# A change to a kernel

A Trainium2 kernel in raw Bass. Each change is traced through the code before it is run; then its result is given, and at the end why.

## The inputs

From the reference program:

~~~python
D_MODEL = 1024
BATCH = 1
SEQ = 256
DEPTH = 2
N_EVEN = (DEPTH + 1) // 2
N_ODD = DEPTH // 2
DIFF_HEADS = 4
DIFF_QK_DIM = 64
DIFF_V_DIM = 2 * DIFF_QK_DIM
ATTN_Q_BLOCK = 128
MOBA_HEADS = 4
MOBA_HEAD_DIM = 128
MOBA_BLOCK = 256
MOBA_TOPK = 3
MOBA_Q_CHUNK = 64
DIFF_QK_W = DIFF_HEADS * 2 * DIFF_QK_DIM
DIFF_V_W = DIFF_HEADS * DIFF_V_DIM
MOBA_W = MOBA_HEADS * MOBA_HEAD_DIM
HY_IN_W = 2 * DIFF_QK_W + DIFF_V_W + 3 * MOBA_W
HY_MIX_W = DIFF_V_W + MOBA_W
GLA_HEADS = 4
GLA_K_W = D_MODEL // 2
GLA_V_W = D_MODEL
GLA_DK = GLA_K_W // GLA_HEADS
GLA_DV = GLA_V_W // GLA_HEADS
GLA_GATE_RANK = 16
GLA_GATE_NORM = 16.0
GLA_CHUNK = 64
GLA_IN_W = 2 * GLA_K_W + 2 * GLA_V_W + GLA_GATE_RANK
D_FF = 4 * D_MODEL
ROPE_THETA = 10000.0
LN_EPS = 1e-5
RMS_EPS = 1e-5
DEEPNORM_ALPHA = (2 * DEPTH) ** 0.25
DEEPNORM_BETA = (8 * DEPTH) ** -0.25
N_MIXERS = 2
N_ATTN_LAYERS = (DEPTH + 1) // 2
N_POOL_LAYERS = DEPTH // 2
GRID_W = 64
EPS = 1e-6
HEAD_DIM = 64
N_KV_HEADS = 4
def setup_inputs(seed=0):
    out = dict(first_inputs(seed))
    for name, value in second_inputs(seed + 1).items():
        if name != "x":
            out[name + "_2"] = value
    return out
def setup_inputs(seed=0):
    import zlib
    import numpy as np
    out = dict(_drawn_inputs(seed))
    spreads = {}
    factors = {'diff_subln': 8.0,
     'gla_b_gate': 8.0,
     'gla_norm': 8.0,
     'attn_norm_2': 3.687,
     'attn_q_gain_2': 8.0,
     'attn_k_gain_2': 7.687,
     'xattn_norm_2': 7.551,
     'mem_norm_2': 5.282,
     'ffn_conv_b_2': 2.941}
    for name, (base, spread) in spreads.items():
        noise = np.random.default_rng([zlib.crc32(name.encode()), seed]).standard_normal(out[name].shape)
        drawn = base * np.exp(spread * noise) if base else spread * noise
        out[name] = jnp.asarray(drawn.astype(out[name].dtype))
    for name, factor in factors.items():
        out[name] = (out[name] * factor).astype(out[name].dtype)
    return out
~~~

## The kernel

This version passes the check below. Parts that the changes do not touch are left out, as marked.

~~~python
from contextlib import ExitStack
import numpy as np
import concourse.bass as bass
from concourse import mybir
from concourse.alu_op_type import AluOpType as ALU
ACT = mybir.ActivationFunctionType
AX = mybir.AxisListType.X
F32 = mybir.dt.float32
F32R = mybir.dt.float32r
BF16 = mybir.dt.bfloat16
U8 = mybir.dt.uint8
P = 128
D = 1024
T = 256
TT = T // P
KT = D // P
D_FF = 4096
D_FF2 = 2816
DEPTH = 2
ALPHA = (2 * DEPTH) ** 0.25
EPS_LN = 1e-5
# ... lines 22 to 25 left out
SLAB = 2048
RING = 4
RAWS = 2
LOOKAHEAD = 3
CH = 512
GLA_COLS = 3088
SQ_GROUPS = D_FF // 256
# ... lines 33 to 39 left out
C_TRI = C_MASK + P
C_ROPE_D = C_TRI + P
C_ROPE_M = C_ROPE_D + 4 * 64
C_ROPE_X = C_ROPE_M + 4 * 128
# ... lines 44 to 50 stand in the diff
XA_P, XA_PT, XA_K, XA_V = 0, 1024, 5632, 7680
PO_M, PO_W = 0, 2048
A_ALL = 9728
class Stage:
    slabs = frees = readies = 0
    def __init__(self, n, evacs, readies=0):
        self.s0, self.f0, self.r0 = Stage.slabs, Stage.frees, Stage.readies
# ... lines 58 to 60 left out
def plan():
    Stage.slabs = Stage.frees = Stage.readies = 0
    st = {}
    st["hy_in"] = Stage(12, 12, 6)
    st["hy_out"] = Stage(4, 0, 2)
    st["ffn0"] = Stage(2 * SQ_GROUPS, SQ_GROUPS)
    st["gla"] = Stage(13, 5 + 8, 4)
    st["gla_out"] = Stage(4, 0, 2)
    st["ffn1"] = Stage(2 * SQ_GROUPS, SQ_GROUPS)
# ... lines 70 to 78 left out
NORMS = ["hy_heads", "ln_mix0", "ln_ffn0", "gla_heads", "ln_mix1", "mem0", "ln_ffn1", "attn", "qk_k", "qk_q0", "qk_q1",
         "xattn0", "ffn0", "mem1", "pool", "xattn1", "ffn1", "final"]
PREPS = ["hy_in", "hy_out", "ffn0", "gla", "gla_out", "ffn1", "mem0", "qkv", "wo", "xq0", "xo0", "conv0", "mem1", "xq1", "xo1", "conv1"]
XNS = ["hy_heads", "gla_heads", "attn", "qk_heads", "xattn0", "x_heads0", "ffn0", "pool", "xattn1", "x_heads1", "ffn1", "final"]
XS = ["mix0", "ffn0", "mix1", "ffn1", "wo", "xo0", "conv0", "pool", "xo1", "conv1"]
QKV_COLS = [D, 0, CH]
# ... lines 85 to 89 left out
def norm_count(name, t=TT - 1):
    return 2 * NORMS.index(name) + t + 1
def at(i, step, k):
    return k if i is None else i * step + k
def build(nc, d):
    st, S = plan()
    out = d["out"]
    with ExitStack() as ctx:
        def sb(name, shape, dt=F32):
            return ctx.enter_context(nc.sbuf_tensor(name, shape, dt))
        def sem(name):
            return ctx.enter_context(nc.semaphore(name))
        raw = sb("raw", [P, RAWS, SLAB])
        wh = sb("wh", [P, RING, SLAB], F32R)
        wl = sb("wl", [P, RING, SLAB], F32R)
        xh = sb("xh", [P, KT, T], F32R)
        xl = sb("xl", [P, KT, T], F32R)
        hh = sb("hh", [P, 2, 2, T], F32R)
        hl = sb("hl", [P, 2, 2, T], F32R)
        X = sb("X", [P, TT, D])
        xn = sb("xn", [P, TT, D])
        arena = sb("arena", [P, A_ALL])
        qk = sb("qk", [P, 16, T])
        gains = sb("gains", [P, 4, D])
        con = sb("con", [P, C_ALL])
        lvmask = sb("lvmask", [P, 8 * P], U8)
        zero_bf = sb("zero_bf", [P, CH], BF16)
        bfc = sb("bfc", [P, 2 * P], BF16)
        lam = sb("lam", [P, 4])
        subln = sb("subln", [P, P])
        qkg = sb("qkg", [P, 2, 64])
        ropeg = sb("ropeg", [P, 4, TT, 64])
        glag = sb("glag", [P, T])
        cw = sb("cw", [P, 2, 4, 2 * FT2])
        var = sb("var", [P, TT, 20])
        rstd = sb("rstd", [P, TT, 20])
# ... lines 126 to 131 stand in the diff
        rr = sb("rr", [P, TT, 24])
        qsc = sb("qsc", [P, TT, 2, 16])
        one_row = sb("one_row", [1, P])
        ps = [ctx.enter_context(nc.psum_tensor(f"ps{i}", [P, CH], F32)) for i in range(8)]
# ... lines 136 to 143 left out
        def ar(col, *dims):
            n = int(np.prod(dims))
            v = arena[:, col:col + n]
            if len(dims) == 2:
                v = v.rearrange("p (a b) -> p a b", b=dims[1])
            elif len(dims) == 3:
                v = v.rearrange("p (a b c) -> p a b c", b=dims[1], c=dims[2])
            return v
        xflat = xn[:, :, :].rearrange("p t d -> p (t d)")
# ... lines 153 to 157 left out
        kd = xn[:, 0, :].rearrange("p (t n) -> p t n", t=TT)
# ... lines 159 to 165 left out
        def bank2(b):
            return ps[b][:, :].rearrange("p (a t) -> p a t", t=T)
        def bank4(b):
            return ps[b][:, :].rearrange("p (a t) -> p a t", t=P)
# ... lines 170 to 173 left out
        def slab_dn(buf, slot):
            return buf[:, slot, :].rearrange("p (k n) -> p k n", n=D)
# ... lines 176 to 180 left out
        slab_used = sem("slab_used")
# ... lines 182 to 191 left out
        cw_done = sem("cw_done")
        gain_loaded = [sem(f"gain_loaded{i}") for i in range(4)]
        pool_init = sem("pool_init")
        pool_order = sem("pool_order")
# ... lines 196 to 201 stand in the diff
        lam_sum = sem("lam_sum")
        lam_exp = sem("lam_exp")
        rope_done = sem("rope_done")
        blk_T = sem("blk_T")
# ... lines 206 to 221 left out
        hid_lo = sem("hid_lo")
# ... lines 223 to 225 left out
        ff_first = sem("ff_first")
# ... lines 227 to 286 left out
        def _(sp):
# ... lines 288 to 300 left out
            def ffn(s0, w1, w2):
# ... lines 302 to 323 left out
            sp.dma_start(X[:, :, :], d["x"][0].rearrange("(t p) d -> p t d", p=P)).then_inc(x_loaded, 16)
# ... lines 325 to 353 left out
            for t in range(TT):
                sp.wait_ge(xn_ready, xn_count("final", t))
                sp.dma_start(out[0, t * P:(t + 1) * P, :], xn[:, t, :]).then_inc(out_done, 16)
            sp.wait_ge(out_done, 16 * TT)
        @block.gpsimd
        def _(pool):
            def gain(k):
                nc.gpsimd.dma_start(gains[:, k % 4, :], d[GAINS[k]].partition_broadcast(P))\
                    .then_inc(gain_loaded[k % 4], 16)
# ... lines 363 to 365 left out
            def step(ins):
                order[0] += 1
                ins.then_inc(pool_order, 1)
                pool.wait_ge(pool_order, order[0])
            def norm(name, nh, scale, eps, ln=False, col=0):
                for t in range(TT):
                    pool.wait_ge(var_ready, norm_count(name, t))
                    dst = rstd[:, t, col:col + nh]
                    src = mv[:, t, 1:2] if ln else var[:, t, col:col + nh]
                    step(nc.gpsimd.tensor_scalar(dst, src, scale, eps, ALU.mult, ALU.add))
                    nc.gpsimd.tensor_tensor(dst, dst, mhalf[:, 0:nh], ALU.pow).then_inc(rstd_ready, 1)
# ... lines 377 to 398 left out
            for k in range(4):
                gain(k)
            pool.wait_ge(pool_init, 3)
            norm("hy_heads", 4, 1.0 / 128, EPS_RMS1)
            norm("ln_mix0", 1, 1.0, EPS_LN, ln=True)
            pool.wait_ge(x_ready, x_count("mix0"))
            gain(4), gain(5)
            step(nc.gpsimd.memset(wup, 0.0))
# ... lines 407 to 413 stand in the diff
            for lv in range(1, len(LEVELS) + 2):
                s = (LEVELS + [P])[lv - 1]
                b2, e2 = two(ar(GL_B, 4, T), s), two(gE[:, lv % 2], s)
                mid = b2[:, :, 0, s - 1:s].to_broadcast([P, 4 * T // (2 * s), s])
# ... lines 418 to 423 left out
            norm("gla_heads", 4, 1.0 / 256, EPS_RMS1)
            pool.wait_ge(xn_ready, xn_count("gla_heads"))
            key_zeros("gqa", range(0, 8, 2))
            load_mem()
            norm("ln_mix1", 1, 1.0, EPS_LN, ln=True)
            pool.wait_ge(x_ready, x_count("mix1"))
            gain(8), gain(9)
# ... lines 431 to 437 stand in the diff
            pool.wait_ge(xn_ready, xn_count("attn"))
            gain(13)
            for name, (h0, nh) in zip(("qk_k", "qk_q0", "qk_q1"), QK_HEADS):
                norm(name, nh, 1.0 / 64, EPS_RMS2, col=h0)
            norm("xattn0", 1, 1.0 / D, EPS_RMS2)
            pool.wait_ge(xn_ready, xn_count("xattn0"))
            gain(14)
            pool.wait_ge(xn_ready, xn_count("x_heads0"))
            load_mem()
            norm("ffn0", 1, 1.0 / D, EPS_RMS2)
            pool.wait_ge(xn_ready, xn_count("ffn0"))
            gain(15)
            norm("mem1", 1, 1.0 / D, EPS_RMS2)
            pool.wait_ge(mem_normed, 2 * TT)
            gain(16)
            pool.wait_ge(hid_lo, 2 * SQ_GROUPS + CV_GROUPS)
            nc.gpsimd.dma_start(ar(PO_M, TT, 4 * T), d["c_pool"].rearrange("(t p) n -> p t n", p=P)).then_inc(pool_loaded, 16)
            nc.gpsimd.dma_start(ar(PO_W, 8, T), d["pool_w"].rearrange("g (k p) n -> p (g k) n", p=P)).then_inc(pool_loaded, 16)
            norm("pool", 1, 1.0 / D, EPS_RMS2)
            pool.wait_ge(xn_ready, xn_count("pool"))
            gain(17)
            for name in ("xattn1", "ffn1", "final"):
                norm(name, 1, 1.0 / D, EPS_RMS2)
        @block.scalar
        def _(act):
            order = [0]
            def step(ins):
                order[0] += 1
                ins.then_inc(act_order, 1)
                act.wait_ge(act_order, order[0])
            def split(s, i=None, dstep=0):
# ... lines 469 to 471 left out
                if s >= RING:
                    act.wait_ge(slab_used, at(i, dstep, s - RING + 1))
                nc.scalar.activation(wh[:, s % RING, :], raw[:, s % RAWS, :], ACT.Copy).then_inc(wh_ready, 1)
            def prep(name, base=0, ts=range(TT)):
                for t in ts:
# ... lines 477 to 480 left out
            def copy_a(stage, k, dst, i=None, nstep=0, base=0):
                s = stage.s0 + k[1]
                act.wait_ge(bank_ready, at(i, nstep, stage.r0 + k[0] + 1))
                nc.scalar.activation(dst(0), ps[base + 2 * (k[0] % 2)][:, :], ACT.Copy).then_inc(bank_free, 1)
                act.wait_ge(slab_used, at(i, 2 * nstep, s + 2))
                nc.scalar.activation(dst(1), ps[base + 2 * (k[0] % 2) + 1][:, :], ACT.Copy).then_inc(bank_free, 1)
            def copy_b(stage, j, dst, scale=1.0, base=0):
                act.wait_ge(slab_used, stage.s0 + j + 1)
                nc.scalar.activation(dst, bank2(base + j % 4), ACT.Copy, scale=scale).then_inc(bank_free, 1)
            def splits(stage, a, b):
                for j in range(a, b):
                    split(stage.s0 + j + LOOKAHEAD)
            def rms_stats(src, w, v, ts=range(TT)):
# ... lines 494 to 499 stand in the diff
                for f in range(0, len(fills), 2):
                    kind, n = fills[f]
                    act.wait_ge(blk_T, base + f + 1)
                    if kind:
                        for a in range(2):
                            kp = key_pairs(kind, n + a * (2 if kind == "gqa" else 1))
                            for u in range(2):
                                hs = slice(64 * u, 64 * u + 64)
# ... lines 508 to 511 left out
            def softmax(pairs, q0):
                def copy_pT(q):
# ... lines 514 to 520 left out
                    nc.scalar.activation(ar(HY_PT, 2, CH)[:, q % 2, 0:w], ps[ring(kind) + q % 2][:, 0:w], ACT.Copy).then_inc(wT_copied, 1)
                for q, (kind, t, j) in enumerate(pairs, q0):
# ... lines 523 to 528 left out
                    for u in range(2):
                        ins = nc.scalar.activation(ar(pa, 2, 2, T)[:, q % 2, u, 0:w], bank2((q - q0) % ring(kind))[:, u, 0:w], ACT.Exp,
                                                   bias=nb[:, t, c + u:c + u + 1],
                                                   scale=qsc[:, t, 0, c + u:c + u + 1] if kind == "gqa" else SCALE[kind],
                                                   accum_out=rs[:, t, c + u:c + u + 1])
# ... lines 534 to 536 left out
            def ffn(name, base):
                stage = st[name]
                s0 = stage.s0
                r, h = ar(SQ_R, 2, CH), ar(SQ_H, 2, CH)
                def group(g, i=None):
                    up = s0 + 2 * g - 1 if g else s0
                    act.wait_ge(slab_used, at(i, 4, up + 1))
                    nc.scalar.activation(r[:, g % 2, :], ps[g % 2][:, :], ACT.Relu).then_inc(bank_free, 1)
                    act.wait_ge(hid_sq, at(i, 2, base + g + 1))
                    nc.scalar.activation(hh[:, g % 2, :, :].rearrange("p k t -> p (k t)"), h[:, g % 2, :], ACT.Copy).then_inc(hid_hi, 1)
                split(s0 + LOOKAHEAD)
                group(0)
                with act.Fori(0, (SQ_GROUPS - 2) // 2) as i:
                    for g in (1, 2):
                        split(s0 + 2 * g - 1 + LOOKAHEAD, i, 4)
# ... lines 552 to 560 stand in the diff
                cg, cv, sg, h = ar(CV_G, 2, 2, T), ar(CV_V, 2, 2, T), ar(CV_S, 2, CH), ar(CV_H, 2, CH)
                def mid(bank, dst, ft, i):
                    for a in range(2):
                        f = at(i, 8, ft + a)
                        ins = nc.scalar.activation(dst[:, a, :], bank2(bank)[:, a, :], ACT.Identity,
                                                   scale=cw[:, l, 1, bass.ds(f, 1)], bias=cw[:, l, 3, bass.ds(f, 1)])
                    ins.then_inc(conv_mid, 1)
                def group(g, i=None):
# ... lines 569 to 571 left out
                    act.wait_ge(slab_used, at(i, 12, up + 1))
# ... lines 573 to 576 left out
                    act.wait_ge(slab_used, at(i, 12, up + 2))
# ... lines 578 to 581 left out
                    nc.scalar.activation(hh[:, g % 2, :, :].rearrange("p k t -> p (k t)"), h[:, g % 2, :], ACT.Copy).then_inc(hid_hi, 1)
# ... lines 583 to 602 left out
            nc.scalar.activation(cw[:, :, :, :].rearrange("p l a j -> p (l a j)"), ps[7][:, 0:16 * FT2], ACT.Copy).then_inc(cw_done, 1)
# ... lines 604 to 608 left out
            for t in range(TT):
                act.wait_ge(pv_done, Q_HY + 6 * t + 4)
                nc.scalar.activation(ar(HY_SQ, TT, CH)[:, t, :], ps[out_bank("diff", t, 0)][:, :], ACT.Square).then_inc(sq_done, 1)
            prep("hy_out")
            splits(st["hy_out"], 1, 3)
# ... lines 614 to 620 stand in the diff
            nc.scalar.activation(hlow, bank2(2)[:, 1, :], ACT.Copy).then_inc(bank_free, 1)
            def qk_copy(j):
                splits(g, 1 + j, 2 + j)
                act.wait_ge(slab_used, g.s0 + 2 + j)
# ... lines 625 to 627 left out
            for t in range(TT):
                act.wait_ge(z_ready, t + 1)
                step(nc.scalar.activation(gTmp[:, t, :], ps[4 + t][:, :], ACT.Abs))
                step(nc.scalar.activation(gTmp[:, t, :], gTmp[:, t, :], ACT.Exp, scale=-1.0))
                nc.scalar.activation(gTmp[:, t, :], gTmp[:, t, :], ACT.Ln, bias=1.0).then_inc(ln_done, 1)
# ... lines 633 to 654 left out
            for t in range(TT):
                rv = ar(A_NAT, TT, 2048)[:, t, D:2 * D]
# ... lines 657 to 661 left out
            for t in range(TT):
                act.wait_ge(go_ready, t + 1)
                for hp in range(2):
                    ins = nc.scalar.activation(xn[:, t, hp * CH:(hp + 1) * CH], ps[t + 2 * hp][:, :], ACT.Square)
# ... lines 666 to 668 left out
            prep("ffn1")
            splits(st["gla_out"], 3, 4)
            rms_stats(mem, mem_loaded, lambda t: 16)
            ffn("ffn1", SQ_GROUPS)
            def splits_stats(stage, x):
                rms_stats(X, x_ready, x_at(x), (0,))
                splits(stage, 1, 3)
                rms_stats(X, x_ready, x_at(x), (1,))
            def keys(l, j):
                copy_b(st[f"mem{l}"], j, xk[:, 2 * j:2 * j + 2, :])
            def mem_values(l, c, base):
# ... lines 680 to 685 stand in the diff
                keys(0, j)
                splits(g, j + 1, j + 2)
            splits(g, 5, 6)
            mem_values(0, 0, 0)
# ... lines 690 to 694 left out
            for c, (h0, nh) in enumerate(QK_HEADS):
                splits(g, 2 * c, 2 * c + 2)
                copy_a(g, (c, 2 * c), lambda t: nat[:, t, QKV_COLS[c]:QKV_COLS[c] + CH], base=4)
                for t in range(TT):
                    e = 2 * c + t
                    act.wait_ge(bank_free, g.f0 + 4 + e + 1)
                    if e >= 2:
                        act.wait_ge(var_ready, norm_count("qk_k", 0) + e - 2)
                    nc.scalar.activation(ar(QK_SQ, 2, CH)[:, e % 2, 0:64 * nh], nat[:, t, 64 * h0:64 * (h0 + nh)], ACT.Square).then_inc(sq_done, 1)
# ... lines 704 to 708 left out
            for l in range(2):
# ... lines 710 to 724 left out
                conv(f"conv{l}", l, 2 * SQ_GROUPS + CV_GROUPS * l, 0)
# ... lines 726 to 745 left out
        def _(dve):
            order = [0]
            def step(ins):
                order[0] += 1
                ins.then_inc(dve_order, 1)
            def sync():
                dve.wait_ge(dve_order, order[0])
            def split(s, i=None, dstep=0):
# ... lines 754 to 756 left out
                nc.vector.tensor_tensor(wl[:, s % RING, :], raw[:, s % RAWS, :], wh[:, s % RING, :].bitcast(F32), ALU.subtract)\
                    .then_inc(wl_ready, 1)
            def splits(stage, a, b):
                for j in range(a, b):
                    split(stage.s0 + j + LOOKAHEAD)
            def prep(name, base=0, ts=range(TT)):
                for t in ts:
                    for half in range(2):
                        dve.wait_ge(xh_done, 4 * PREPS.index(name) + 2 * t + half + 1)
                        part = slice(4 * half, 4 * half + 4), slice(t * P, (t + 1) * P)
                        nc.vector.tensor_tensor(xl[:, part[0], part[1]], bank4(base + t + 2 * half), xh[:, part[0], part[1]].bitcast(F32),
                                                ALU.subtract).then_inc(bank_free, 1)
            def gain(name):
                k = GK[name]
                dve.wait_ge(gain_loaded[k % 4], 16 * (k // 4 + 1))
                return gains[:, k % 4, :]
            def ln_part(c, t, wait_ct, base=0):
                cs = slice(c * CH, (c + 1) * CH)
                wait_ct(c, t)
                step(nc.vector.scalar_tensor_tensor(X[:, t, cs], X[:, t, cs], ALPHA, ps[base + 2 * c + t][:, :], ALU.mult, ALU.add))
                sync()
                step(nc.vector.bn_stats(bst[:, t, c, :], X[:, t, cs]))
                if c == 1:
                    sync()
                    nc.vector.bn_aggr(mv[:, t, :], bst[:, t, :, :].rearrange("p c s -> p (c s)")).then_inc(var_ready, 1)
            def ln_center(kind, l, t):
                gg = gain(f"ln_{kind}_g{l}")
                dve.wait_ge(var_ready, norm_count(f"ln_{kind}{l}", t))
                step(nc.vector.scalar_tensor_tensor(X[:, t, :], X[:, t, :], mv[:, t, 0:1], gg, ALU.subtract, ALU.mult))
            def ln_scale(kind, l, t):
                bb = gain(f"ln_{kind}_b{l}")
                sync()
                dve.wait_ge(rstd_ready, norm_count(f"ln_{kind}{l}", t))
                nc.vector.scalar_tensor_tensor(X[:, t, :], X[:, t, :], rstd[:, t, 0:1], bb, ALU.mult, ALU.add).then_inc(x_ready, 1)
            def ln_mix(l, stage):
                w = wait_a(stage)
                ln_part(0, 0, w), ln_part(1, 0, w)
                ln_center("mix", l, 0), ln_scale("mix", l, 0)
                splits(stage, 1, 2)
                ln_part(0, 1, w)
# ... lines 797 to 811 stand in the diff
                        dve.wait_ge(bank_ready, stage.r0 + c + 1)
                    else:
                        dve.wait_ge(slab_used, stage.s0 + 2 * c + 2)
                return w
            def wait_ffn(s_end, f):
                def w(c, t):
                    if t == 0:
                        dve.wait_ge(ff_first, f + 1)
                    else:
                        dve.wait_ge(slab_used, s_end)
                return w
            def residual(c, t, wait_ct, base=0):
                cs = slice(c * CH, (c + 1) * CH)
                wait_ct(c, t)
                ins = nc.vector.tensor_tensor(X[:, t, cs], ps[base + 2 * c + t][:, :], X[:, t, cs], ALU.add)
                if c == 1:
                    ins.then_inc(x_ready, 1)
            def residual_rms(stage, name, gain_name):
# ... lines 830 to 832 left out
                rms_apply(name, gain_name, ts=(0,))
# ... lines 834 to 836 left out
                rms_apply(name, gain_name, ts=(1,))
            def rms_apply(name, gain_name, src=X, dst=xn, done=xn_ready, ts=range(TT)):
                gg = gain(gain_name)
                for t in ts:
                    dve.wait_ge(rstd_ready, norm_count(name, t))
                    nc.vector.scalar_tensor_tensor(dst[:, t, :], src[:, t, :], rstd[:, t, 0:1], gg, ALU.mult, ALU.mult).then_inc(done, 1)
            def blocks(base, fills, bank=4):
                for f in range(1, len(fills), 2):
                    kind, n = fills[f]
                    dve.wait_ge(blk_T, base + f + 1)
                    if kind:
                        for a in range(2):
                            kp = key_pairs(kind, n + a * (2 if kind == "gqa" else 1))
                            for u in range(2):
                                hs = slice(64 * u, 64 * u + 64)
# ... lines 852 to 855 left out
            def softmax(pairs, q0, after):
                def post(q):
                    kind, t, j = pairs[q - q0]
                    w = width(kind, t)
                    if kind == "diff":
# ... lines 861 to 867 left out
                        nc.vector.scalar_tensor_tensor(p[:, 0, 0:w], p[:, 0, 0:w], rr[:, t, c:c + 1], p[:, 1, 0:w],
                                                       ALU.mult, ALU.subtract).then_inc(diff_w, 1)
                    else:
# ... lines 871 to 873 left out
                        nc.vector.tensor_copy(ar(pbuf(kind)[1], 2, CH)[:, q % 2, 0:2 * w], ps[ring(kind) + q % 2][:, 0:2 * w]).then_inc(pT_copied, 1)
                for q, (kind, t, j) in enumerate(pairs, q0):
# ... lines 876 to 880 left out
                    if kind == "gqa":
                        ins = nc.vector.tensor_tensor(nb[:, t, c:c + 2], mx[:, t, c:c + 2], qsc[:, t, 1, c:c + 2], ALU.mult)
                    else:
                        ins = nc.vector.tensor_scalar(nb[:, t, c:c + 2], mx[:, t, c:c + 2], -SCALE[kind], None, ALU.mult)
# ... lines 885 to 892 left out
            def heads_out(dst, src, col, n, w, t):
                return nc.vector.tensor_tensor(dst.rearrange("p (h w) -> p h w", w=w), src.rearrange("p (h w) -> p h w", w=w),
                                               rr[:, t, col:col + n].unsqueeze(2).to_broadcast([P, n, w]), ALU.mult)
            def rope(x, tmp, g, half, cos, sin):
                xg = x.rearrange("p (g a h) -> p g a h", a=2, h=half)
                tg = tmp.rearrange("p (g a h) -> p g a h", a=2, h=half)
                for a in range(2):
                    tab = sin[:, a * half:(a + 1) * half].unsqueeze(1).to_broadcast([P, g, half])
                    step(nc.vector.tensor_tensor(tg[:, :, a, :], xg[:, :, 1 - a, :], tab, ALU.mult))
                sync()
                xw = x.rearrange("p (g w) -> p g w", w=2 * half)
                step(nc.vector.tensor_tensor(xw, xw, cos.unsqueeze(1).to_broadcast([P, g, 2 * half]), ALU.mult))
                sync()
                return nc.vector.tensor_tensor(x, x, tmp, ALU.add)
            def ffn(name, base):
                stage = st[name]
                s0 = stage.s0
                r, h = ar(SQ_R, 2, CH), ar(SQ_H, 2, CH)
                def group(g, i=None):
                    dve.wait_ge(bank_free, at(i, 2, stage.f0 + 4 + g + 1))
                    nc.vector.tensor_tensor(h[:, g % 2, :], r[:, g % 2, :], r[:, g % 2, :], ALU.mult).then_inc(hid_sq, 1)
                    dve.wait_ge(hid_hi, at(i, 2, base + g + 1))
                    nc.vector.tensor_tensor(hl[:, g % 2, :, :].rearrange("p k t -> p (k t)"), h[:, g % 2, :],
                                            hh[:, g % 2, :, :].rearrange("p k t -> p (k t)").bitcast(F32), ALU.subtract).then_inc(hid_lo, 1)
                split(s0 + LOOKAHEAD)
                group(0)
                with dve.Fori(0, (SQ_GROUPS - 2) // 2) as i:
                    for g in (1, 2):
                        split(s0 + 2 * g - 1 + LOOKAHEAD, i, 4)
# ... lines 922 to 930 stand in the diff
                cg, cv, sg, h = ar(CV_G, 2, 2, T), ar(CV_V, 2, 2, T), ar(CV_S, 2, CH), ar(CV_H, 2, CH)
                def taps(bank, dst, ft, e, i):
                    dve.wait_ge(conv_mid, at(i, 8, cbase + e + 1))
                    for a in range(2):
                        ins = nc.vector.scalar_tensor_tensor(dst[:, a, 1:T], bank2(bank)[:, a, 0:T - 1], cw[:, l, 0, bass.ds(at(i, 8, ft + a), 1)],
                                                             dst[:, a, 1:T], ALU.mult, ALU.add)
                    ins.then_inc(conv_tap, 1)
                    dve.wait_ge(conv_tap, at(i, 8, cbase + e + 1))
                    for a in range(2):
                        ins = nc.vector.scalar_tensor_tensor(dst[:, a, 0:T - 1], bank2(bank)[:, a, 1:T], cw[:, l, 2, bass.ds(at(i, 8, ft + a), 1)],
                                                             dst[:, a, 0:T - 1], ALU.mult, ALU.add)
                    ins.then_inc(bank_free, 1)
                def group(g, i=None):
# ... lines 944 to 951 left out
                    nc.vector.tensor_tensor(h[:, g % 2, :], sg[:, g % 2, :], cv[:, g % 2].rearrange("p a t -> p (a t)"), ALU.mult).then_inc(hid_sq, 1)
# ... lines 953 to 955 left out
                    nc.vector.tensor_tensor(hl[:, g % 2, :, :].rearrange("p k t -> p (k t)"), h[:, g % 2, :],
                                            hh[:, g % 2, :, :].rearrange("p k t -> p (k t)").bitcast(F32), ALU.subtract).then_inc(hid_lo, 1)
# ... lines 958 to 976 left out
            nc.vector.tensor_reduce(lam[:, 2:4], pairs4[:, :, 0, :], AX, ALU.add).then_inc(lam_sum, 1)
# ... lines 978 to 995 left out
            for t in range(TT):
                rope(nat[:, t, 0:1024], xn[:, 0, :], 16, 32, rope_d[0][:, t, :], rope_d[1][:, t, :]).then_inc(rope_done, 1)
# ... lines 998 to 1000 left out
            for t in range(TT):
                rope(nat[:, t, 1024:2048], xn[:, 0, :], 8, 64, rope_m[0][:, t, :], rope_m[1][:, t, :]).then_inc(rope_done, 1)
# ... lines 1003 to 1007 left out
            step(nc.vector.tensor_scalar(lam[:, 2:3], lam[:, 2:3], LAMBDA_INIT, None, ALU.add))
            blocks(0, HY_FILLS)
            def moba_out(t):
# ... lines 1011 to 1013 left out
                return heads_out(xn[:, t, CH:D], ps[out_bank("moba", t, 0)][:, :], 8, 4, P, t)
            softmax(HY_PAIRS, Q_HY, lambda k: moba_out(0).then_inc(moba_free, 1) if k == 5 else None)
            for t in range(TT):
                dve.wait_ge(sq_done, t + 1)
                nc.vector.tensor_reduce(var[:, t, 0:4], ar(HY_SQ, TT, CH)[:, t, :].rearrange("p (h w) -> p h w", w=P), AX, ALU.add)\
                    .then_inc(var_ready, 1)
            for t in range(TT):
                if t:
                    moba_out(t)
                dve.wait_ge(rstd_ready, t + 1)
                dst = xn[:, t, 0:CH].rearrange("p (h w) -> p h w", w=P)
                step(nc.vector.tensor_tensor(dst, bank4(out_bank("diff", t, 0)), rstd[:, t, 0:4].unsqueeze(2).to_broadcast([P, 4, P]), ALU.mult))
                sync()
                nc.vector.tensor_tensor(dst, dst, subln[:, :].unsqueeze(1).to_broadcast([P, 4, P]), ALU.mult).then_inc(xn_ready, 1)
                prep("hy_out", ts=(t,))
                if t == 0:
                    splits(st["hy_out"], 0, 1)
            ln_mix(0, st["hy_out"])
            prep("ffn0")
            splits(st["hy_out"], 3, 4)
# ... lines 1034 to 1039 stand in the diff
            for t in range(TT):
                dve.wait_ge(ln_done, t + 1)
                nc.vector.scalar_tensor_tensor(gg[:, t, :], ps[4 + t][:, :], 0.0, gTmp[:, t, :], ALU.min, ALU.subtract).then_inc(g_ready, 1)
            splits(g, 2, 5)
            att = ar(GL_ATT, TT, 4, P)
            dve.wait_ge(pool_init, 4)
            def decayed(lv):
# ... lines 1047 to 1052 left out
                nc.vector.tensor_tensor(z2[:, :, 0, :], k2[:, :, 0, :], e2[:, :, 0, :], ALU.mult)
                nc.vector.tensor_tensor(z2[:, :, 1, :], q2[:, :, 1, :], e2[:, :, 1, :], ALU.mult).then_inc(zlev_ready, 1)
# ... lines 1055 to 1067 left out
            for t in range(TT):
                rv = ar(A_NAT, TT, 2048)[:, t, D:2 * D].rearrange("p (h w) -> p h w", w=T)
                dve.wait_ge(r_act, t + 1)
                nc.vector.tensor_tensor(rv, rv, glag[:, :].unsqueeze(1).to_broadcast([P, 4, T]), ALU.mult).then_inc(sr_done, 1)
            splits(st["gla_out"], 0, 1)
            for t in range(TT):
                dve.wait_ge(sq_done, TT + t + 1)
                nc.vector.tensor_reduce(var[:, t, 0:4], xn[:, t, :].rearrange("p (h w) -> p h w", w=T), AX, ALU.add).then_inc(var_ready, 1)
            for t in range(TT):
                dve.wait_ge(rstd_ready, norm_count("gla_heads", t))
                for hp in range(2):
                    step(nc.vector.tensor_tensor(xn[:, t, hp * CH:(hp + 1) * CH].rearrange("p (h w) -> p h w", w=T), bank2(t + 2 * hp),
                                                 rstd[:, t, 2 * hp:2 * hp + 2].unsqueeze(2).to_broadcast([P, 2, T]), ALU.mult))
                sync()
                dve.wait_ge(sr_done, t + 1)
                nc.vector.tensor_tensor(xn[:, t, :], xn[:, t, :], ar(A_NAT, TT, 2048)[:, t, D:2 * D], ALU.mult).then_inc(xn_ready, 1)
                prep("gla_out", ts=(t,))
            ln_mix(1, st["gla_out"])
            prep("ffn1")
            splits(st["gla_out"], 3, 4)
            rms_apply("mem0", "mem_norm0", mem, mem, mem_normed)
# ... lines 1089 to 1096 stand in the diff
            g = st["qkv"]
            nat = ar(A_NAT, TT, 1536)
            def head_sums(c, t):
                h0, nh = QK_HEADS[c]
                dve.wait_ge(sq_done, 2 * TT + 2 * c + t + 1)
                nc.vector.tensor_reduce(var[:, t, h0:h0 + nh], ar(QK_SQ, 2, CH)[:, t, 0:64 * nh].rearrange("p (h w) -> p h w", w=64),
                                        AX, ALU.add).then_inc(var_ready, 1)
            def axial(c, t):
# ... lines 1105 to 1111 left out
                for b in range(2):
                    step(nc.vector.tensor_tensor(t5[:, :, :, b, :], x5[:, :, :, 1 - b, :],
                                                 s5[:, :, b, :].unsqueeze(1).to_broadcast([P, nh, 2, 16]), ALU.mult))
# ... lines 1115 to 1117 left out
                step(nc.vector.tensor_tensor(x3, x3, ropeg[:, k, t, :].unsqueeze(1).to_broadcast([P, nh, 64]), ALU.mult))
# ... lines 1119 to 1123 left out
            for t in range(TT):
                x3 = nat[:, t, D:D + 256].rearrange("p (h w) -> p h w", w=64)
                dve.wait_ge(rstd_ready, norm_count("qk_k", t))
                step(nc.vector.tensor_tensor(x3, x3, rstd[:, t, 16:20].unsqueeze(2).to_broadcast([P, 4, 64]), ALU.mult))
# ... lines 1128 to 1130 left out
                for u in range(2):
                    ins = nc.vector.tensor_tensor(kdt[:, :, u, :], x.rearrange("p (g w) -> p g w", w=64),
                                                  tmp.rearrange("p (g w) -> p g w", w=64), ALU.add)
                ins.then_inc(rope_done, 1)
            for c in (1, 2):
                splits(g, 2 * c, 2 * c + 2)
                for t in range(TT):
# ... lines 1138 to 1140 left out
                    nc.vector.tensor_tensor(x, x, tmp, ALU.add).then_inc(rope_done, 1)
# ... lines 1142 to 1144 left out
            for t in range(TT):
                dve.wait_ge(rstd_ready, norm_count("qk_q1", t))
# ... lines 1147 to 1149 left out
            def qk_heads(t):
# ... lines 1151 to 1154 left out
                heads_out(xn[:, t, CH:D], ps[out_bank("gqa", t, 4)][:, :], 8, 8, 64, t).then_inc(xn_ready, 1)
# ... lines 1156 to 1161 left out
            for l in range(2):
# ... lines 1163 to 1193 left out
                if l == 0:
# ... lines 1195 to 1199 left out
                    for t in range(TT):
                        for c in range(2):
                            cs = slice(c * CH, (c + 1) * CH)
# ... lines 1203 to 1206 left out
                        ins.then_inc(x_ready, 1)
# ... lines 1208 to 1212 left out
        def _(pe):
            def slab(s, i=None, step=0):
                pe.wait_ge(wl_ready, at(i, step, s + 1))
# ... lines 1216 to 1228 left out
            def chunk_a(stage, c, j, i=None, cstep=0, free=None, base=0, between=None):
                for half in range(2):
                    s = stage.s0 + j + half
                    slab(s, i, 2 * cstep)
                    wa, wb = slab_a(wh, s % RING), slab_a(wl, s % RING)
                    for t in range(TT):
# ... lines 1235 to 1239 left out
                        ts = slice(t * P, (t + 1) * P)
                        for k in range(4):
# ... lines 1242 to 1244 left out
                            ins = nc.tensor.matmul(o, xl[:, kt, ts], wa[:, k, :], start=False, stop=(kt == KT - 1))
                        if half == 1 and t == 0:
                            ins.then_inc(bank_ready, 1)
                    ins.then_inc(slab_used, 1)
                    if between:
                        between(half)
            def project_out(stage, src, w, v):
                for t in range(TT):
                    ts = slice(t * P, (t + 1) * P)
                    prep(src, w, v, ts=(t,))
                    for c in range(2):
                        for half in range(2):
                            s = stage.s0 + 2 * c + half
                            slab(s)
                            if c == 0:
                                pe.wait_ge(bank_free, stage.f0 + 2 * t + half + 1)
                            wa, wb = slab_a(wh, s % RING), slab_a(wl, s % RING)
                            o = ps[2 * c + t][:, :]
                            for k in range(4):
                                kt = 4 * half + k
                                nc.tensor.matmul(o, xh[:, kt, ts], wa[:, k, :], start=(kt == 0), stop=False)
                                nc.tensor.matmul(o, xh[:, kt, ts], wb[:, k, :], start=False, stop=False)
                                ins = nc.tensor.matmul(o, xl[:, kt, ts], wa[:, k, :], start=False, stop=(kt == KT - 1))
                            if t == 1:
                                ins.then_inc(slab_used, 1)
                        if t == 0:
                            ins.then_inc(bank_ready, 1)
            def slab_up(s, bank, tiles=(0, 1), i=None, step=0, stage=None):
                slab(s, i, step)
                wa, wb = slab_b(wh, s % RING), slab_b(wl, s % RING)
                for a in tiles:
                    o = bank2(bank)[:, a, :]
                    cs = slice(a * P, (a + 1) * P)
                    for kt in range(KT):
                        if stage and a == tiles[0] and kt % 4 == 0:
                            pe.wait_ge(bank_free, stage.f0 + 3 + kt // 4)
                        nc.tensor.matmul(o, wa[:, kt, cs], xh[:, kt, :], start=(kt == 0), stop=False)
                        nc.tensor.matmul(o, wa[:, kt, cs], xl[:, kt, :], start=False, stop=False)
                        ins = nc.tensor.matmul(o, wb[:, kt, cs], xh[:, kt, :], start=False, stop=(kt == KT - 1))
                ins.then_inc(slab_used, 1)
# ... lines 1285 to 1302 stand in the diff
            def ffn(name, base):
                stage = st[name]
                s0 = stage.s0
# ... lines 1306 to 1314 stand in the diff
                    for g in (1, 2):
# ... lines 1316 to 1323 stand in the diff
                def up(g, i=None):
                    s = s0 + 3 * g - 1 if g else s0
                    for a in range(2):
                        pe.wait_ge(bank_free, at(i, 8, stage.f0 + 2 * g + a + 1))
                        slab_up(s + a, 2 * (g % 2) + a, i=i, step=12, stage=None if g or a else stage)
                def down(g, i=None, last=False):
                    pe.wait_ge(hid_lo, at(i, 4, base + g + 1))
                    slab_down(s0 + 3 * g + 4 if not last else s0 + 3 * g + 2, g % 2, i, 12, last)
# ... lines 1332 to 1334 left out
                with pe.Fori(0, n) as i:
                    for g in range(1, 5):
                        up(g, i)
                        down(g - 1, i)
                for g in range(1 + 4 * n, CV_GROUPS):
                    up(g)
                    down(g - 1)
                down(CV_GROUPS - 1, last=True)
# ... lines 1343 to 1356 left out
            def scores(q, bank, kind, t, j):
# ... lines 1358 to 1360 left out
                ts = slice(t * P, (t + 1) * P)
# ... lines 1362 to 1467 left out
            for t in range(TT):
                nc.tensor.matmul(ps[4 + t][:, :], one_row[:, :], bgate, start=True, stop=False)
                nc.tensor.matmul(ps[4 + t][:, :], hlow[:, t * P:(t + 1) * P], wup, start=False, stop=True).then_inc(z_ready, 1)
# ... lines 1471 to 1478 left out
            def level(lv):
# ... lines 1480 to 1487 left out
                for t in range(1 if lv == 8 else TT):
                    ts = slice(t * P, (t + 1) * P)
# ... lines 1490 to 1541 left out
            for l in range(2):
# ... lines 1543 to 1550 left out
                if l == 0:
# ... lines 1552 to 1556 left out
                    for ct in range(KT):
                        for t in range(TT):
                            lo, hi = (0, P + POOL_REACH) if t == 0 else (P - POOL_REACH, T)
                            ins = nc.tensor.matmul(bank2(4 + ct // 2)[:, ct % 2, lo:hi], xn[:, t, ct * P:(ct + 1) * P],
                                                   M[:, t, (ct // 2) * T + lo:(ct // 2) * T + hi], start=(t == 0), stop=(t == 1),
                                                   skip_group_check=True)
# ... lines 1563 to 1637 left out
~~~

## The check

Each version is built for the chip and then run in the instruction-level simulator with its race detector on. The run must end, and the outputs must be finite and agree with the reference within bounds. A version can fail by a data race, a semaphore race, a deadlock, NaN or inf, wrong values, a read of memory that it has not written, or a refusal by the build. The simulator fills memory that was never written with NaN and refuses most reads of bytes that still belong to an earlier tile.

## Change 1, to the kernel above

~~~diff
--- before.py
+++ after.py
@@ -44,7 +44,7 @@
 C_ALL = C_ROPE_X + 4 * 64
 A_NAT = 0
 HY_P, HY_PT, HY_SQ = 6144, 7168, 8192
-SQ_R, SQ_H = 0, 1024
+SQ_R, SQ_H, SQ_JUNK = 0, 1024, 2048
 CV_G, CV_V, CV_S, CV_H = 0, 1024, 2048, 3072
 GL_G, GL_B, GL_Z, GL_ATT, GL_A01 = 4096, 5120, 6144, 8192, 9216
 QK_SQ, QK_TMP, QK_P, QK_PT = 3072, 4096, 3072, 4096
@@ -126,6 +126,8 @@
         mhalf = sb("mhalf", [P, 20])
         bst = sb("bst", [P, TT, 2, 6])
         mv = sb("mv", [P, TT, 2])
+        lnsum = sb("lnsum", [P, TT, 2])
+        nmean = sb("nmean", [P, TT])
         mx = sb("mx", [P, TT, 24])
         nb = sb("nb", [P, TT, 24])
         rs = sb("rs", [P, TT, 24])
@@ -196,6 +198,7 @@
         dve_order = sem("dve_order")
         act_order = sem("act_order")
         var_ready = sem("var_ready")
+        mean_ready = sem("mean_ready")
         rstd_ready = sem("rstd_ready")
         x_ready = sem("x_ready")
         xn_ready = sem("xn_ready")
@@ -407,7 +410,7 @@
             nc.gpsimd.dma_start(qk_hi[112:128, 0:512], d["gla_w_gate_up"]).then_inc(gla_small, 16)
             nc.gpsimd.dma_start(bgate, d["gla_b_gate"].unsqueeze(0)).then_inc(gla_small, 16)
             nc.gpsimd.memset(arena[:, GL_ATT:GL_ATT + 1024], 0.0).then_inc(pool_init, 1)
-            norm("ln_ffn0", 1, 1.0, EPS_LN, ln=True)
+            norm("ln_ffn0", 1, 1.0 / D, EPS_LN)
             pool.wait_ge(x_ready, x_count("ffn0"))
             gain(6), gain(7)
             pool.wait_ge(b_copied, TT)
@@ -431,7 +434,7 @@
             norm("mem0", 1, 1.0 / D, EPS_RMS2)
             pool.wait_ge(mem_normed, TT)
             gain(10)
-            norm("ln_ffn1", 1, 1.0, EPS_LN, ln=True)
+            norm("ln_ffn1", 1, 1.0 / D, EPS_LN)
             pool.wait_ge(x_ready, x_count("ffn1"))
             gain(11), gain(12)
             norm("attn", 1, 1.0 / D, EPS_RMS2)
@@ -494,6 +497,11 @@
                 for t in ts:
                     act.wait_ge(w, v(t))
                     nc.scalar.activation(xn[:, t, :], src[:, t, :], ACT.Square, accum_out=var[:, t, 0:1]).then_inc(var_ready, 1)
+            def ln_squares(l):
+                for t in range(TT):
+                    act.wait_ge(mean_ready, TT * l + t + 1)
+                    nc.scalar.activation(ar(SQ_JUNK, TT, D)[:, t, :], X[:, t, :], ACT.Square, bias=nmean[:, t:t + 1], accum_out=var[:, t, 0:1])\
+                        .then_inc(var_ready, 1)
             def x_at(name):
                 return lambda t: x_count(name, t)
             def blocks(base, fills, bank=4):
@@ -552,9 +560,9 @@
                         split(s0 + 2 * g + LOOKAHEAD, i, 4)
                         group(g, i)
                 g = SQ_GROUPS - 1
-                splits(stage, 2 * g - 1, 2 * g + 1)
+                splits(stage, 2 * g - 1, 2 * g)
                 group(g)
-                splits(stage, 2 * g + 1, 2 * g + 2)
+                splits(stage, 2 * g, 2 * g + 1)
             def conv(name, l, base, cbase):
                 stage = st[name]
                 s0 = stage.s0
@@ -614,7 +622,9 @@
             prep("ffn0")
             splits(st["hy_out"], 3, 4)
             ffn("ffn0", 0)
+            ln_squares(0)
             prep("gla")
+            splits(st["ffn0"], 2 * SQ_GROUPS - 1, 2 * SQ_GROUPS)
             g = st["gla"]
             splits(g, 0, 1)
             act.wait_ge(slab_used, g.s0 + 1)
@@ -680,6 +690,8 @@
                 copy_a(st[f"mem{l}"], (c, 4 + 2 * c), lambda t: ar(XA_V, TT, D)[:, t, c * CH:(c + 1) * CH], base=base)
             g = st["mem0"]
             prep("mem0")
+            splits(st["ffn1"], 2 * SQ_GROUPS - 1, 2 * SQ_GROUPS)
+            ln_squares(1)
             splits(g, 0, 1)
             rms_stats(X, x_ready, x_at("ffn1"))
             for j in range(4):
@@ -797,15 +809,25 @@
                 splits(stage, 2, 3)
                 ln_part(1, 1, w)
                 ln_center("mix", l, 1), ln_scale("mix", l, 1)
-            def ln_ffn(l, f):
+            def ln_ffn(l, f, splits_between=None):
                 w = wait_ffn(st[f"ffn{l}"].s0 + 2 * SQ_GROUPS, f)
-                ln_part(0, 0, w, 4), ln_part(1, 0, w, 4)
-                if l:
-                    ln_part(0, 1, w, 4), ln_part(1, 1, w, 4)
-                ln_center("ffn", l, 0), ln_scale("ffn", l, 0)
-                if not l:
-                    ln_part(0, 1, w, 4), ln_part(1, 1, w, 4)
-                ln_center("ffn", l, 1), ln_scale("ffn", l, 1)
+                gg, bb = gain(f"ln_ffn_g{l}"), gain(f"ln_ffn_b{l}")
+                for t in range(TT):
+                    for c in range(2):
+                        cs = slice(c * CH, (c + 1) * CH)
+                        w(c, t)
+                        step(nc.vector.scalar_tensor_tensor(X[:, t, cs], X[:, t, cs], ALPHA, ps[4 + 2 * c + t][:, :], ALU.mult, ALU.add,
+                                                            accum_out=lnsum[:, t, c:c + 1]))
+                    sync()
+                    nc.vector.tensor_scalar(nmean[:, t:t + 1], lnsum[:, t, 0:1], lnsum[:, t, 1:2], -1.0 / D, ALU.add, ALU.mult)\
+                        .then_inc(mean_ready, 1)
+                    dve.wait_ge(mean_ready, TT * l + t + 1)
+                    step(nc.vector.scalar_tensor_tensor(xn[:, t, :], X[:, t, :], nmean[:, t:t + 1], gg, ALU.add, ALU.mult))
+                    sync()
+                    dve.wait_ge(rstd_ready, norm_count(f"ln_ffn{l}", t))
+                    nc.vector.scalar_tensor_tensor(X[:, t, :], xn[:, t, :], rstd[:, t, 0:1], bb, ALU.mult, ALU.add).then_inc(x_ready, 1)
+                    if t == 0 and splits_between:
+                        splits(*splits_between)
             def wait_a(stage):
                 def w(c, t):
                     if t == 0:
@@ -922,9 +944,9 @@
                         split(s0 + 2 * g + LOOKAHEAD, i, 4)
                         group(g, i)
                 g = SQ_GROUPS - 1
-                splits(stage, 2 * g - 1, 2 * g + 1)
+                splits(stage, 2 * g - 1, 2 * g)
                 group(g)
-                splits(stage, 2 * g + 1, 2 * g + 2)
+                splits(stage, 2 * g, 2 * g + 1)
             def conv(name, l, base, cbase):
                 stage = st[name]
                 s0 = stage.s0
@@ -1034,6 +1056,7 @@
             ffn("ffn0", 0)
             ln_ffn(0, 0)
             prep("gla")
+            splits(st["ffn0"], 2 * SQ_GROUPS - 1, 2 * SQ_GROUPS)
             g = st["gla"]
             splits(g, 0, 2)
             gg = ar(GL_G, TT, CH)
@@ -1089,8 +1112,8 @@
             ffn("ffn1", SQ_GROUPS)
             g = st["mem0"]
             prep("mem0")
-            splits(g, 0, 1)
-            ln_ffn(1, 1)
+            splits(st["ffn1"], 2 * SQ_GROUPS - 1, 2 * SQ_GROUPS)
+            ln_ffn(1, 1, splits_between=(g, 0, 1))
             rms_apply("attn", "attn_norm")
             splits(g, 1, 8)
             prep("qkv", 4)
@@ -1285,18 +1308,20 @@
             def open_down():
                 for b in range(4, 8):
                     nc.tensor.matmul(ps[b][:, :], zero_bf[:, 0:P], zero_bf[:, :], start=True, stop=False, skip_group_check=True)
+            def down_part(s, par, t, c, last=False):
+                wa, wb = slab_dn(wh, s % RING), slab_dn(wl, s % RING)
+                o = ps[4 + 2 * c + t][:, :]
+                ts, cs = slice(t * P, (t + 1) * P), slice(c * CH, (c + 1) * CH)
+                for k in range(2):
+                    nc.tensor.matmul(o, hh[:, par, k, ts], wa[:, k, cs], start=False, stop=False, skip_group_check=True)
+                    nc.tensor.matmul(o, hh[:, par, k, ts], wb[:, k, cs], start=False, stop=False, skip_group_check=True)
+                    ins = nc.tensor.matmul(o, hl[:, par, k, ts], wa[:, k, cs], start=False, stop=last and k == 1, skip_group_check=True)
+                return ins
             def slab_down(s, par, i=None, step=0, last=False):
                 slab(s, i, step)
-                wa, wb = slab_dn(wh, s % RING), slab_dn(wl, s % RING)
                 for t in range(TT):
-                    ts = slice(t * P, (t + 1) * P)
                     for c in range(2):
-                        o = ps[4 + 2 * c + t][:, :]
-                        cs = slice(c * CH, (c + 1) * CH)
-                        for k in range(2):
-                            nc.tensor.matmul(o, hh[:, par, k, ts], wa[:, k, cs], start=False, stop=False, skip_group_check=True)
-                            nc.tensor.matmul(o, hh[:, par, k, ts], wb[:, k, cs], start=False, stop=False, skip_group_check=True)
-                            ins = nc.tensor.matmul(o, hl[:, par, k, ts], wa[:, k, cs], start=False, stop=last and k == 1, skip_group_check=True)
+                        ins = down_part(s, par, t, c, last)
                     if last and t == 0:
                         ins.then_inc(ff_first, 1)
                 ins.then_inc(slab_used, 1)
@@ -1306,9 +1331,9 @@
                 def up(g, i=None):
                     pe.wait_ge(bank_free, at(i, 2, stage.f0 + g + 3))
                     slab_up(s0 + 2 * g - 1 if g else s0, g % 2, i=i, step=4, stage=None if g else stage)
-                def down(g, i=None, last=False):
+                def down(g, i=None):
                     pe.wait_ge(hid_lo, at(i, 2, base + g + 1))
-                    slab_down(s0 + 2 * g + 2 if not last else s0 + 2 * g + 1, g % 2, i, 4, last)
+                    slab_down(s0 + 2 * g + 2, g % 2, i, 4)
                 open_down()
                 up(0)
                 with pe.Fori(0, (SQ_GROUPS - 2) // 2) as i:
@@ -1316,8 +1341,20 @@
                         up(g, i)
                         down(g - 1, i)
                 up(SQ_GROUPS - 1)
-                down(SQ_GROUPS - 2)
-                down(SQ_GROUPS - 1, last=True)
+                g, s = SQ_GROUPS - 2, s0 + 2 * SQ_GROUPS - 2
+                pe.wait_ge(hid_lo, base + g + 1)
+                slab(s)
+                for t, c in ((0, 0), (0, 1), (1, 0)):
+                    down_part(s, g % 2, t, c)
+                pe.wait_ge(hid_lo, base + g + 2)
+                slab(s + 1)
+                for c in range(2):
+                    ins = down_part(s + 1, (g + 1) % 2, 0, c, last=True)
+                ins.then_inc(ff_first, 1)
+                down_part(s, g % 2, 1, 1).then_inc(slab_used, 1)
+                for c in range(2):
+                    ins = down_part(s + 1, (g + 1) % 2, 1, c, last=True)
+                ins.then_inc(slab_used, 1)
             def conv(name, base):
                 stage = st[name]
                 s0 = stage.s0
~~~

### Trace

1. The hunks, in order.
- `SQ_JUNK` = 2048: arena columns 2048..4095.
- New tiles `lnsum` [P,2,2] and `nmean` [P,2]; new semaphore `mean_ready`.
- Pool: the `ln_ffn0` and `ln_ffn1` norms now read `var` with scale 1/D instead of `mv`.
- ACT: new `ln_squares(l)` reads X and `nmean`, writes junk and `var[:, t, 0:1]`, and increments `var_ready`.
- ACT `ffn`: the tail splits shrink by one slab. After `ffn("ffn0", 0)` come `ln_squares(0)`, `prep("gla")`, then the postponed split.
- ACT at mem0: `prep("mem0")`, postponed split, `ln_squares(1)`, `splits(g, 0, 1)`.
- DVE `ln_ffn`: rewritten with `accum_out`, `nmean`, xn as the centred buffer and an optional `splits_between`.
- DVE `ffn` tail, and the places after `prep("gla")` and `prep("mem0")`: same slab shift. `splits(g, 0, 1)` moves inside `ln_ffn(1, ...)`.
- PE: `down_part` factored out; the last two down slabs are interleaved over banks 4..7.

2. Arena 2048..4095. `SQ_R` ends at 1024 and `SQ_H` at 2048, so the junk does not touch them. `GL_ATT` starts at 8192. In ffn1 the previous user of part of that range is the gate `ar(A_NAT, TT, 2048)[:, 1, D:2*D]`, columns 3072..4095. DVE reads it in the multiply carrying `xn_ready`, which precedes the gla_out transposes that ACT has already consumed in `prep`. The place of `mem` is not printed. Its mem0 transposes are complete before `ln_squares(1)`, because ACT's `prep("mem0")` comes first. No fault is shown.

3. The arithmetic. `lnsum` halves are written by the two `scalar_tensor_tensor` instructions, each with one PSUM input. `sync()` follows, then `nmean = (s0 + s1) * (-1.0 / D)`, with one pointer scalar and one immediate. `mean_ready` is waited for before `nmean` is read as a scalar. ACT forms `(X + nmean)^2` summed, and Pool forms `var/1024 + 1e-5` to the power in `mhalf`. DVE forms `(X + nmean) * gg` in xn, then `* rstd + bb`. This is the layer norm. X is overwritten only after `rstd_ready`, which follows Pool's wait on `var_ready`, which follows ACT's read of X. ACT and DVE both merely read X in between.

4. Does `var_ready` now mix increments? `NORMS` has ln_ffn0 at index 2, counts 5 and 6. The earlier four come from DVE, before `mean_ready` reaches 1. ln_ffn1 is index 6, counts 13 and 14. mem0 (11, 12) comes from ACT earlier on its queue, and attn (15, 16) comes from ACT later. The order agrees. `var[:, 0, 0:1]` is rewritten for attn only after `x_ready` for t=0, which follows Pool's read. Closed.

5. Gains. Both are taken before the loop. Pool's `gain(11), gain(12)` wait for `x_ready` of ffn1, and the slots they refill are released by that same count. `gain(8), gain(9)` are issued after mix1, without needing ln_ffn1. The `GAINS` list is left out; the printed release points leave no cycle.

6. PE tail, ffn0, with `SQ_GROUPS` = 16. Up 15 is slab s0+29; the down slabs are s0+30 (g=14, par 0) and s0+31 (g=15, par 1). Order: slab 30 into banks 4, 6, 5; slab 31 into banks 4, 6, where `ff_first` is incremented; slab 30 into bank 7, where `slab_used` is incremented; slab 31 into banks 5, 7, then `slab_used`. All eight parts occur once. DVE reads 4 and 6 after `ff_first` while PE writes 5 and 7: different banks. The Trainium skill's tensor-engine page says matmuls complete in program order, so the increment on the last t=0 matmul covers both banks. t=1 waits `slab_used >= s_end` = s0+32, after the last matmul. Clean.

7. Slab counts. The loop's last trip (g=14) splits through s0+31. The new tail splits s0+32, runs group 15, then splits s0+33. The postponed `splits(..., 31, 32)` is s0+34, and `splits(g, 0, 1)` starts from g.s0+3 = s0+35 in gla. ACT's guard for s0+34 is `slab_used >= s0+31`, met once slab 30 is released. That release needs `hid_lo` of group 15, which precedes the split on both queues. No cycle.

8. ffn0 handshake. DVE t=0 raises `mean_ready` to 1 and waits for `rstd_ready`; ACT squares t=0; Pool supplies rstd; DVE finishes t=0. `splits_between` is None, so DVE goes to t=1 and raises it to 2; ACT squares t=1. Then both queues do `prep("gla")`, split s0+34, split s0+35. This passes.

9. ffn1 handshake, same method. Let G = `st["mem0"].s0`.
- ACT queue: `prep("mem0")`; postponed split; `ln_squares(1)` with waits `mean_ready >= 3` and `mean_ready >= 4`; then `splits(g, 0, 1)`, i.e. split(G+3).
- DVE queue: `prep("mem0")`; postponed split; `ln_ffn(1, 1, splits_between=(g, 0, 1))`.
DVE t=0 makes `mean_ready` 3, ACT squares t=0, Pool gives rstd, and DVE writes X for t=0. Next comes `if t == 0 and splits_between: splits(*splits_between)`, which is DVE split(G+3). Only after it does t=1 make `mean_ready` 4.

10. Can DVE's split(G+3) finish before ACT's? It computes `wl = raw - wh` for `wh[:, s % RING, :]`, whose sole writer in this stream is ACT's `split`, which increments `wh_ready`. DVE's waits inside `split` are on lines left out. But reading wh of slab G+3 requires ACT's write of that slab, and without such a wait splits of the passing version would race. So it needs `wh_ready` to count slab G+3.

11. Where is ACT then? `ln_squares(1)` loops `for t in range(TT)` and has done t=0. It sits at `act.wait_ge(mean_ready, TT * l + t + 1)` = 4 with the value at 3. ACT's split(G+3) is behind that wait on the same queue. DVE needs ACT's split(G+3); ACT needs DVE's t=1 mean. Does anything else raise either semaphore? `mean_ready` is incremented only in `ln_ffn`; `wh_ready` comes only from ACT's split. Nothing breaks the circle, and it does not depend on timing.

12. Remaining places. The new tiles add 24 bytes of data per partition. xn is free at both ffn ends: its transposes for hy_out and gla_out are finished, and the mem0 junk write by ACT precedes DVE through `var_ready` and `rstd_ready`. Whether `bgate` or `wup` lies in xn is on unprinted lines and is not assumed.

13. Weighing. The layer-norm mathematics, PSUM interleave and ffn0 handshake hold up on the printed lines. The certain fault is at the end of ffn1: DVE performs slab G+3 between t=0 and t=1, while ACT performs it only after both squares. The forecast is a hang there, on every schedule, with no earlier failure found.

Verdict before the run: it deadlocks (chance of passing: 3 in 100).

### Result

The version deadlocked.

~~~text
DeadlockException: Deadlock detected!
simulate(): machine quiescent with 49 timeline(s) still parked — deadlock:
  core 0 I-1338: parked on SemWait { wait: SyncWait { sync_type: semaphore, id: 125, ant_name: Some("mean_ready"), wait_mode: sem_ge_imm, wait_value: Some(4), wait_reg: None }, receive_overhead_ns: 8 }
  core 0 I-238: parked on SemWait { wait: SyncWait { sync_type: semaphore, id: 103, ant_name: Some("wl_ready"), wait_mode: sem_ge_imm, wait_value: Some(101), wait_reg: None }, receive_overhead_ns: 0 }
  core 0 I-3188: parked on SemWait { wait: SyncWait { sync_type: semaphore, id: 102, ant_name: Some("wh_ready"), wait_mode: sem_ge_imm, wait_value: Some(101), wait_reg: None }, receive_overhead_ns: 7 }
  core 0 I-6710: parked on SemWait { wait: SyncWait { sync_type: semaphore, id: 103, ant_name: Some("wl_ready"), wait_mode: sem_ge_imm, wait_value: Some(101), wait_reg: None }, receive_overhead_ns: 29 }
[cut]
~~~

## Trying a fix

Step 11 found this circle: `mean_ready` at least 4 is ACT's second square, `wh_ready` at least 101 DVE's split, and both `wl_ready` waits likely follow it. The list is cut. ACT must split between its squares, keeping DVE's overlap; ffn0 passes no `splits_between`.

~~~diff
--- before.py
+++ after.py
@@ -498,6 +498,6 @@
                     act.wait_ge(w, v(t))
                     nc.scalar.activation(xn[:, t, :], src[:, t, :], ACT.Square, accum_out=var[:, t, 0:1]).then_inc(var_ready, 1)
-            def ln_squares(l):
-                for t in range(TT):
+            def ln_squares(l, ts=range(TT)):
+                for t in ts:
                     act.wait_ge(mean_ready, TT * l + t + 1)
                     nc.scalar.activation(ar(SQ_JUNK, TT, D)[:, t, :], X[:, t, :], ACT.Square, bias=nmean[:, t:t + 1], accum_out=var[:, t, 0:1])\
@@ -692,6 +692,7 @@
             prep("mem0")
             splits(st["ffn1"], 2 * SQ_GROUPS - 1, 2 * SQ_GROUPS)
-            ln_squares(1)
+            ln_squares(1, (0,))
             splits(g, 0, 1)
+            ln_squares(1, (1,))
             rms_stats(X, x_ready, x_at("ffn1"))
             for j in range(4):
~~~

ACT now squares t=0, splits and squares t=1, the order DVE follows. Its split waits for the last ffn1 slab, which PE releases without the t=1 mean. The `var_ready` counts stay 13 and 14, and no space is added. The remaining risk is a fault hidden behind the hang, such as a race on `SQ_JUNK` or xn with a user on left-out lines. ffn0 used the same code and the run got past it, so a pass is likely. Chance of passing: 87 in 100.

The patched version passed the check.

The run confirms that the repaired queues finish and the outputs agree; the patched version was not run on a chip. The patch cures the circle and keeps DVE's split between the two tiles. It adds no needless order: ACT's second square needs the t=1 mean, which already comes after DVE's split and so after ACT's. Nothing of the change is given up, and no other printed place needs mending.

## Why change 1 failed

The deciding rule comes from the code: an in-order queue gives a later increment only after its earlier waits are met, so a queue must not keep its half of shared work behind an increment that the other queue gives only after it has used that half. ACT kept its split behind `mean_ready` at 4, which DVE gives only after its own split has read what ACT's split writes.

Before the change, both queues ran `splits(g, 0, 1)` directly after `prep("mem0")`, and DVE took the mean itself with `bn_stats` and `bn_aggr`, so no ACT step stood inside the layer norm.

A chip would hang too (not run): the Trainium skill's hang page names unsatisfiable semaphore waits as a cause.

The trace in hindsight. Steps 9 to 11 decided it. Step 10 inferred the `wh_ready` wait, whose line is left out; the message then showed such a wait. Step 5 rested on an unprinted `GAINS`, and steps 2 and 12 left the places of `mem`, `bgate` and `wup` open.

The patched version keeps the junk area, xn as centred buffer and the PSUM interleave, so the simulator found no fault in them there. The trace named no second fault, and the run showed none.

To carry over. When work shared by two in-order engines is moved into or across a handshake between them, list both queues in order with their counts, and check that neither needs the other's half of that work before giving an increment for which the other waits ahead of that half.
